# A change to a kernel

A Trainium2 kernel in raw Bass. Each change is traced through the code before it is run; then its result is given, and at the end why.

## The inputs

From the reference program:

~~~python
D_MODEL = 2048
BATCH = 1
SEQ = 256
DEPTH = 1
ATTN_WIDTH = D_MODEL // 2
SSM_WIDTH = D_MODEL - ATTN_WIDTH
HEAD_DIM = 128
N_HEADS = ATTN_WIDTH // HEAD_DIM
ROT_DIM = HEAD_DIM // 4
ROPE_THETA = 500000.0
DILATED_PATTERNS = ((128, 1), (512, 4), (2048, 16))
ATT_BLOCK = 128
SSM_GROUP = 16
N_SSM_GROUPS = SSM_WIDTH // SSM_GROUP
SSM_STATE = 64
DT_MIN = 1e-3
DT_MAX = 1e-1
D_FF = -(-8 * D_MODEL // (3 * 256)) * 256
IN_WIDTH = 3 * ATTN_WIDTH + SSM_WIDTH
RMS_EPS = 1e-6
N_MEM = 256
LRU_WIDTH = D_MODEL
LRU_BLOCKS = 16
LRU_BLOCK_DIM = LRU_WIDTH // LRU_BLOCKS
CONV_WIDTH = 4
LRU_C = 8.0
N_Q_HEADS = 16
N_KV_HEADS = 4
Q_GROUP = N_Q_HEADS // N_KV_HEADS
WINDOW = 128
BLOCK = 128
N_X_HEADS = 4
X_HEAD_DIM = D_MODEL // N_X_HEADS
D_FF_2 = 4 * D_MODEL
N_BRANCH = 3
ROPE_THETA_2 = 10000.0
EPS = 1e-6
SPLITS = (LRU_WIDTH, LRU_WIDTH, N_Q_HEADS * HEAD_DIM, N_KV_HEADS * HEAD_DIM,
          N_KV_HEADS * HEAD_DIM, N_X_HEADS * X_HEAD_DIM, N_BRANCH * D_MODEL)
def setup_inputs(seed=0):
    out = dict(first_inputs(seed))
    for name, value in second_inputs(seed + 1).items():
        if name != "x":
            out[name + "_2"] = value
    return out
def setup_inputs(seed=0):
    import zlib
    import numpy as np
    out = dict(_drawn_inputs(seed))
    spreads = {}
    factors = {'norm1_g': 5.095,
     'a_re': 200.0,
     'log_dt': 2.679,
     'b_re': 12.067,
     'b_im': 12.04,
     'c_re': 11.556,
     'c_im': 12.088,
     'b_glu': 8.0,
     'norm2_g': 2.972,
     'norm_mem_2': 6.925,
     'br_f_2': 200.0,
     'bi_f_2': 190.862,
     'br_b_2': 200.0,
     'bi_b_2': 193.295,
     'attn_sink_2': 176.576,
     'conv_b_2': 8.0,
     'wr_f_2': 4.773,
     'wi_f_2': 2.736,
     'wr_b_2': 4.746,
     'wi_b_2': 2.699,
     'a_im': 3.06,
     'w_br_attn_2': 3.225}
    for name, (base, spread) in spreads.items():
        noise = np.random.default_rng([zlib.crc32(name.encode()), seed]).standard_normal(out[name].shape)
        drawn = base * np.exp(spread * noise) if base else spread * noise
        out[name] = __import__('jax').numpy.asarray(drawn.astype(out[name].dtype))
    for name, factor in factors.items():
        out[name] = (out[name] * factor).astype(out[name].dtype)
    return out
~~~

## The kernel

This version passes the check below. Parts that the changes do not touch are left out, as marked.

~~~python
import math
from contextlib import ExitStack
import numpy as np
import concourse.bass as bass
from concourse import mybir
D = 2048
T = 256
P = 128
KT = D // P
AW = 1024
HD = 128
H1 = AW // HD
# ... lines 13 to 19 left out
SLOTS = 8
RING = 4
LAG = 3
# ... lines 23 to 52 left out
def wait(eng, sem, value):
    if not isinstance(value, int) or value > 0:
        eng.wait_ge(sem, value)
# ... lines 56 to 62 left out
        self.first = Gemm.bodies_before
# ... lines 64 to 77 left out
def program(nc, A, out):
    f32, f32r, i32 = mybir.dt.float32, mybir.dt.float32r, mybir.dt.int32
    ACT, ALU, AX = mybir.ActivationFunctionType, mybir.AluOpType, mybir.AxisListType
# ... lines 81 to 91 left out
        up, down = A[f"w_gu{c}"], A[f"w_dn{c}"]
# ... lines 93 to 98 left out
    out2 = Gemm(A["w_out2"], 4, unroll=2)
    ffn2 = [(Gemm(A[f"w_up{c}"], 4), Gemm(A[f"w_down{c}"], 4, unroll=2)) for c in range(4)]
# ... lines 101 to 103 left out
    with ctx:
        def sb(name, shape, dt=f32):
            return ctx.enter_context(nc.sbuf_tensor(name, shape, dt))
        def sem(name):
            return ctx.enter_context(nc.semaphore(name))
        RAW = sb("weights", [P, RING, UNITS * GC])
        HI = sb("weights_hi", [P, RING, UNITS * GC], f32r)
        LO = sb("weights_lo", [P, RING, UNITS * GC], f32r)
        XS = sb("x_parts", [P, KT, 2, T], f32r)
        XH, XL = XS[:, :, 0, :], XS[:, :, 1, :]
# ... lines 114 to 117 left out
        Q2 = sb("late", [P, 4096])
        WK = sb("work", [P, 4096])
        vecs = sb("vecs", [P, NVEC])
        ident = sb("ident", [P, P])
# ... lines 122 to 127 left out
        acc = sb("squares", [P, 2, T])
        small = sb("small", [P, 24, 32])
        consts = sb("consts", [P, 4])
        in_parts = sb("in_parts", [96, 2, 2 * T], f32r)
        row_sums = sb("row_sums", [P, 2, 4])
        row_sums2 = sb("row_sums2", [P, 2, 4])
        row_cols = sb("row_cols", [P, 8])
        gate_rows = sb("gate_rows", [P, 2, 512])
        bias_row = sb("bias_row", [P, 512])
        def vec(name, a=0, n=None):
            start, size = VEC[name]
            n = size - a if n is None else n
            return vecs[:, start + a:start + a + n] if isinstance(a, int) else vecs[:, bass.ds(a + start, n)]
# ... lines 141 to 157 left out
        h_rows = H[:, :, :].rearrange("p a t -> p (a t)").rearrange("p (n d) -> p n d", n=2)
        hg_rows = Q2[:, :].rearrange("p (n d) -> p n d", n=2)
        final_row = ZP[:, KT:KT + UT, :].rearrange("p a t -> p (a t)")
        y_rows = ZP[:, 0:KT, :].rearrange("p a t -> p (a t)").rearrange("p (n d) -> p n d", n=2)
        yg_rows = ZP[:, KT:2 * KT, :].rearrange("p a t -> p (a t)").rearrange("p (n d) -> p n d", n=2)
        post_rows = [view(wk, 0, [D]), view(wk, D, [D])]
# ... lines 164 to 194 left out
        GP = ctx.enter_context(nc.psum_tensor("gemm_psum", [P, 4, 512], f32))
        bank_a = ctx.enter_context(nc.psum_tensor("bank_a", [P, 2, T], f32))
        bank_s = ctx.enter_context(nc.psum_tensor("bank_s", [P, 2, T], f32))
        bank_b = ctx.enter_context(nc.psum_tensor("bank_b", [P, 2, T], f32))
        bank_y = ctx.enter_context(nc.psum_tensor("bank_y", [P, 2, T], f32))
# ... lines 200 to 202 left out
        evac = [sem(f"evac{n}") for n in range(2)]
# ... lines 204 to 212 left out
        hi_done, lo_done, mm_done = sem("hi_done"), sem("lo_done"), sem("mm_done")
# ... lines 214 to 232 left out
        x_final, yh_done, yl_done, gated = sem("x_final"), sem("yh_done"), sem("yl_done"), sem("gated")
# ... lines 234 to 238 left out
        pre_hi, pre_lo, up_sq, up_hi = sem("pre_hi"), sem("pre_lo"), sem("up_sq"), sem("up_hi")
        up_lo = sem("up_lo")
        half_done, scaled, silu_scaled = sem("half_done"), sem("scaled"), sem("silu_scaled")
        ones_set = sem("ones_set")
# ... lines 243 to 249 stand in the diff
        def parts_loaded(eng, q, i):
            wait(eng, bu_done, q(4, i - 1))
            step = in_scratch[ix(q()), 32 * i:32 * i + 32]
            for p, segments in enumerate((slice(0, 3, 2), slice(1, 4, 2), slice(0, 4, 3))):
                eng.dma_start(in_parts[32 * p:32 * p + 32, i % 2, :].bitcast(f32).rearrange("r (s t) -> r s t", s=2),
# ... lines 255 to 257 left out
        def _(sp):
            sp.dma_start(vecs[:, :], A["vecs"]).then_inc(vecs_in, 16)
            first_tile = {in_qk: 0, in_v: 2, mem_k: 3, mem_v: 5}
            def next_parts(g, b, j):
                q, half = b.halved().plus(first_tile[g]), b.c % 2
# ... lines 263 to 270 left out
            for g in stages:
                if g is mem_k:
                    sp.wait_ge(late_out, 32)
                for b, _ in g.stretches(sp, peel=g in (in_u, in_qk, out_attn)):
                    for j in range(SLOTS):
# ... lines 276 to 278 left out
                        sp.dma_start(RAW[:, j % RING:j % RING + 1, 0:g.kt * GC],
                                     g.w[ix(b(2, j // UNITS)), j % UNITS].rearrange("a p n -> p a n"))\
                          .then_inc(raw_in[j % RING], 16)
# ... lines 282 to 289 left out
            for n in range(8):
                sp.wait_ge(x_final, n + 1)
                cols = slice(512 * (n % 4), 512 * (n % 4) + 512)
                sp.dma_start(out[:, n // 4, cols], h_rows[:, n // 4, cols]).then_inc(stored, 16)
            sp.wait_ge(stored, 16 * 8)
        @block.tensor
        def _(pe):
            def first_of(b):
                return isinstance(b(), int) and b() == 0
            def rows(g, b, j, operands, squared=False, rows_before=False):
                bank = 2 * (b.c % 2)
                wait(pe, lo_done, b(SLOTS, SLOTS * g.first + j + 1))
                if j == 0 and first_of(b.plus(-(b.c % 2))) and not rows_before:
                    pe.wait_ge(evac[b()], g.first)
                elif j == 0:
                    wait(pe, evac[0], b(1, g.first - 1))
# ... lines 306 to 311 stand in the diff
                    size = min(512 - at % 512, (j + 1) * g.kt * GC - at)
# ... lines 313 to 327 stand in the diff
                if j % UNITS == 0 and rows_before:
                    pe.wait_ge(evac[0], g.first - 1 + p)
                    pe.wait_ge(evac[1], g.first - 1 + p)
                elif j % UNITS == 0:
                    wait(pe, evac[p], b(1, g.first))
                xh, xl, off = operands
                for n in range(2):
                    for k in range(g.kt):
# ... lines 336 to 338 left out
                        if tokens_out:
                            cols = slice(k * GC, (k + 1) * GC)
                            wh, wl = HI[:, j % RING, cols], LO[:, j % RING, cols]
                            ah, al = xh[:, kk, n * P:(n + 1) * P], xl[:, kk, n * P:(n + 1) * P]
                            pe.matmul(o, ah, wh, start=first, stop=False)
                            pe.matmul(o, al, wh, start=False, stop=False)
                            mm = pe.matmul(o, ah, wl, start=False, stop=end)
                        else:
                            cols = slice(k * GC + n * P, k * GC + (n + 1) * P)
                            wh, wl = HI[:, j % RING, cols], LO[:, j % RING, cols]
                            pe.matmul(o, wh, xh[:, kk, :], start=first, stop=False)
                            pe.matmul(o, wh, xl[:, kk, :], start=False, stop=False)
                            mm = pe.matmul(o, wl, xh[:, kk, :], start=False, stop=end)
                mm.then_inc(mm_done, 1)
            def unit_pairs(g, b, j, rows_before):
# ... lines 354 to 360 left out
                for n in range(2):
                    for k in range(g.kt):
                        kk = (j % UNITS) * g.kt + k
                        first, end = j % UNITS == 0 and k == 0, j % UNITS == UNITS - 1 and k == g.kt - 1
                        cols = slice(k * GC + n * P, k * GC + (n + 1) * P)
# ... lines 366 to 600 left out
            def memory(slot, b):
# ... lines 602 to 617 left out
                if slot == 5 and half == 1:
                    wait(pe, pt_copied, h(1, HEADS + 1))
                    for d in range(4):
                        bank = (bank_b, bank_y)[d // 2]
                        for kt in range(2):
                            mm = pe.matmul(bank[:, d % 2, :], mv[:, 2 * (d // 2) + kt, (d % 2) * P:(d % 2 + 1) * P],
                                           m_probs_t[:, kt, :], start=kt == 0, stop=kt == 1)
                    mm.then_inc(pv_done, 1)
            def merged_turn(c):
# ... lines 627 to 629 left out
                for t in range(4):
                    bank = ((bank_a, bank_s), (bank_b, bank_y))[c % 2][t // 2]
                    for n in range(2):
                        mm = pe.transpose(bank[:, t % 2, n * P:(n + 1) * P], merged[:, n, (4 * c + t) * P:(4 * c + t + 1) * P],
                                          ident[:, :])
                mm.then_inc(merged_turned, 1)
            for n, g in enumerate(branches):
                for b, _ in g.stretches(pe, peel=True):
                    for j in range(SLOTS):
# ... lines 639 to 650 left out
                        rows(g, b, j, u if b.c % 2 else x, rows_before=n > 0)
            for b, _ in out2.stretches(pe, peel=True):
                for j in range(SLOTS):
                    if b() == 0 and j == 4:
# ... lines 655 to 682 stand in the diff
                                pe.wait_ge(z_diag, 1)
                                pe.wait_ge(pre_lo, 4)
                                pe.matmul(bank_a[:, 0, :], ones[:, :], rms[:, 1, :], start=True, stop=True).then_inc(z_row, 1)
                        unit_pairs(up, b, j, rows_before=first_of(b))
                for b, _ in down.stretches(pe, peel=True):
# ... lines 688 to 708 stand in the diff
            return events, At(None, 0, g.bodies - 1)
        @block.scalar
        def _(act):
            links = [0]
            def link(ins):
                links[0] += 1
                ins.then_inc(act_link, 1)
                act.wait_ge(act_link, links[0])
            def upper(g, b, j):
                wait(act, raw_in[j % RING], b(32, 32 * g.first + 16 * (j // RING) + 16))
                wait(act, mm_done, b(SLOTS, SLOTS * g.first + j - RING + 1))
# ... lines 720 to 729 left out
            def nothing(slot, b):
# ... lines 731 to 905 left out
            def row_square(source, sums, n, b, count):
                act.wait_ge(h_sq, count)
                act.activation(acc[:, :, :].rearrange("p a t -> p (a t)"), source[:, n, 512 * b:512 * b + 512], ACT.Square,
                               accum_out=sums[:, n, b:b + 1]).then_inc(h_sq, 1)
# ... lines 910 to 929 left out
                def f(slot, b):
                    if slot == 0 and first == 0 and isinstance(b(), int) and b() == 0:
                        act.wait_ge(h_summed, 1)
                        act.activation(row_cols[:, 2:4], row_cols[:, 0:2], ACT.Sqrt, scale=1.0 / D, bias=consts[:, 0:1]).then_inc(h_root, 1)
                    if slot == 1 and not (isinstance(b(), int) and b() == 0):
                        gated_upper(b.before(), first)
                    if slot in (3, 7):
                        half_out(g, b, slot, ZP[:, 8:10, :])
                    if slot == 5:
                        wait(act, scaled, b(1, first + 1))
                        act.activation(ZP[:, 4:6, :], ZP[:, 2:4, :], ACT.Silu).then_inc(silu_done, 1)
                return f
            def down_after(up, first, events):
                def f(slot, b):
                    if slot == 1 and isinstance(b(), int) and b() == 0:
                        gated_upper(At(None, 0, up.bodies - 1), first)
                    events(slot, b)
# ... lines 947 to 963 left out
            def lru_constants():
                link(act.activation(small[:, 0, :], vec("lam"), ACT.Abs))
                act.activation(small[:, 1, :], small[:, 0, :], ACT.Exp, scale=-1.0).then_inc(lam_exp, 1)
            done = 0
            for n, (up, down) in enumerate(ffn1):
                late = stream(act, up, upper, late, up_events(up, done), tail=last_residual_hi if n == 0 else None)
                late = stream(act, down, upper, late, down_after(up, done, last_down_events if n == 2 else nothing),
                              tail=(second_constants, lru_constants, None)[n])
                done += up.bodies
            def last_block_hi():
                residual_hi(3, 4, "mix_pre")
            def block_roots(slot):
                if slot == 0:
# ... lines 977 to 984 stand in the diff
            def gelu_gate(b):
                wait(act, evac[0], b(1, lru_gate.first))
                wait(act, evac[1], b(1, lru_gate.first))
                t = gr[:, ix(b(4, -4), 4), :]
                act.activation(t, t, ACT.Gelu_apprx_tanh).then_inc(gr_done, 1)
            def lru(slot, b, before):
                c = b.plus(before)
# ... lines 992 to 1087 left out
                def f():
                    if n == 0:
                        act.wait_ge(oh_done, H1 + 15)
                    if n == 1:
                        act.wait_ge(oh_done, HEADS + 4)
                    act.wait_ge(mm_done, SLOTS * (branches[n].first + 8))
                    for c in range(3 if n == 0 else 4):
                        upper_chunk(src, hi, c)
                return f
            def merged_chunk(c):
                act.wait_ge(merged_turned, c + 1)
                for t in range(2):
                    bank = ((bank_a, bank_s), (bank_b, bank_y))[c % 2][t]
                    ins = act.activation(XH[:, 4 * c + 2 * t:4 * c + 2 * t + 2, :], bank[:, :, :], ACT.Copy)
                ins.then_inc(op_hi, 1)
            def branch_events(n):
                def f(slot, b):
                    if n == 0:
                        local(slot, b)
                    if n == 1:
                        if isinstance(b(), int) and b() == 0:
                            local(slot, At(None, 0, 8))
                            if slot == 3:
                                act.wait_ge(oh_done, HEADS)
                                upper_chunk(q_late, UH, 3)
                        memory(slot, b)
                    gates(n, slot, b)
                    if n == 2 and b() == 7 and slot in (0, 2, 4):
                        act.wait_ge(mm_done, SLOTS * (branches[2].first + 7))
                        merged_chunk(slot // 2)
                return f
# ... lines 1119 to 1161 stand in the diff
                if slot == 2:
                    act.wait_ge(z_sq, 2)
                    act.activation(row_cols[:, 6:8], row_cols[:, 4:6], ACT.Sqrt, scale=1.0 / D, bias=consts[:, 0:1]).then_inc(z_root, 1)
            def squared_upper(b, p, first):
                wait(act, scaled, b(2, done + first + p + 1))
                act.activation(up_square, up_space, ACT.Square).then_inc(up_sq, 1)
                wait(act, up_sq, b(2, first + p + 1))
                act.activation(UH[:, ix(b(4, 2 * p), 2), :], up_square, ACT.Copy).then_inc(up_hi, 1)
            def up2_events(g, first):
                def f(slot, b):
                    if slot < 3 and first == 0 and isinstance(b(), int) and b() == 0:
                        sum_squares(slot)
                    if slot == 2 and not (isinstance(b(), int) and b() == 0):
                        squared_upper(b.before(), 1, first)
                    if slot in (3, 7):
                        half_out(g, b, slot, up_half)
                    if slot == 6:
                        squared_upper(b, 0, first)
                return f
            def down2_after(first, events):
                def f(slot, b):
                    if slot == 2 and isinstance(b(), int) and b() == 0:
                        squared_upper(At(None, 0, 3), 1, first)
# ... lines 1185 to 1195 stand in the diff
            def link(ins):
                links[0] += 1
                ins.then_inc(dve_link, 1)
                dve.wait_ge(dve_link, links[0])
            def lower(g, b, j):
                wait(dve, hi_done, b(SLOTS, SLOTS * g.first + j + 1))
                cols = slice(0, g.kt * GC)
                dve.tensor_tensor(LO[:, j % RING, cols], RAW[:, j % RING, cols], HI[:, j % RING, cols].bitcast(f32),
                                  ALU.subtract).then_inc(lo_done, 1)
            def taken(g, b, slot):
                wait(dve, mm_done, b(SLOTS, SLOTS * g.first + slot + 1))
# ... lines 1207 to 1216 left out
            def lower_and_x(g, b, j):
                if b() == 0 and j < 4:
                    dve.wait_ge(x_in[j], 16)
                    dve.wait_ge(xh_done, j + 1)
                    for k in range(4 * j, 4 * j + 4):
                        ins = dve.scalar_tensor_tensor(XL[:, k, :], H[:, k, :], vec("norm1", k, 1), XH[:, k, :].bitcast(f32),
# ... lines 1223 to 1420 left out
            def body_taken(g, b):
                wait(dve, mm_done, SLOTS * (g.first + b() + 1))
                return GP[:, 2 * (b() % 2):2 * (b() % 2) + 2, :], slice(512 * b(), 512 * b() + 512)
# ... lines 1424 to 1507 left out
                def f(slot, b):
                    early = first == 0 and isinstance(b(), int) and b() == 0
                    if early and slot < 2:
                        second_norm(slot)
                    if slot == 0 and not (isinstance(b(), int) and b() == 0):
                        product(g, b.before(), first)
                    if slot == 2 and not (isinstance(b(), int) and b() == 0):
                        gated_lower(b.before(), first)
                    if slot in (3, 7):
                        halves_added(b, slot, 2 * first, ZP[:, 2 + slot - 3:4 + slot - 3, :], ZP[:, 8:10, :])
                    if slot == 4:
                        if early:
                            spread_copied(2)
                        wait(dve, evac[0], b(1, g.first + 1))
                        dve.tensor_tensor(ZP[:, 2:4, :], ZP[:, 2:4, :], row(rms[:, 0, :]), ALU.mult).then_inc(scaled, 1)
                    if slot == 6:
                        wait(dve, silu_done, b(1, first + 1))
                        dve.tensor_tensor(ZP[:, 4:6, :], ZP[:, 4:6, :], row(rms[:, 0, :]), ALU.mult).then_inc(silu_scaled, 1)
                return f
            def down_events(up, g, first):
                def f(slot, b):
                    if isinstance(b(), int) and b() == 0:
                        last_of_up(slot, up, first)
                    if slot == 7:
                        residual_summed(g, b)
# ... lines 1533 to 1583 left out
            done = 0
            for n, (up, down) in enumerate(ffn1):
                late = stream(dve, up, lower, late, up_events(up, done), tail=last_residual_lower if n == 0 else None)
                late = stream(dve, down, lower, late, last_down_events if n == 2 else down_events(up, down, done),
                              tail=(second_constants, lru_constants, None)[n])
# ... lines 1589 to 1591 left out
            def block_norms(slot):
                if slot == 0:
                    dve.wait_ge(h_sq, 24)
                    dve.tensor_reduce(row_cols[:, 0:2], row_sums[:, :, :], AX.X, ALU.add)
                    link(dve.tensor_reduce(row_cols[:, 4:6], row_sums2[:, :, :], AX.X, ALU.add))
                    dve.memset(small[:, 23, 4:5], 0.0).then_inc(h_summed, 1)
                if slot == 1:
# ... lines 1599 to 1607 stand in the diff
                if slot == 3:
                    spread_copied(3)
                    dve.memset(small[:, 23, 5:6], 0.0).then_inc(row_copied, 2)
            def lru_in_events(slot, b):
# ... lines 1612 to 1615 left out
            def lru(slot, b, before):
                c = b.plus(before)
                if slot == 0:
                    for n in range(2):
                        src = xr[:, ix(c(2, n)), :].rearrange("p a t -> p (a t)")
# ... lines 1621 to 1624 left out
                        dve.tensor_scalar(v, src, tap(1), vec("conv_b", c(2, n), 1), ALU.mult, ALU.add).then_inc(conv_step, 1)
                        wait(dve, conv_step, c(6, 3 * n + 1))
                        dve.scalar_tensor_tensor(v[:, 1:T], src[:, 0:T - 1], tap(0), v[:, 1:T], ALU.mult, ALU.add).then_inc(conv_step, 1)
                        wait(dve, conv_step, c(6, 3 * n + 2))
                        dve.scalar_tensor_tensor(v[:, 0:T - 1], src[:, 1:T], tap(2), v[:, 0:T - 1], ALU.mult, ALU.add).then_inc(conv_step, 1)
                        wait(dve, conv_step, c(6, 3 * n + 3))
                        dve.scalar_tensor_tensor(v[:, 0:T - 2], src[:, 2:T], tap(3), v[:, 0:T - 2], ALU.mult, ALU.add).then_inc(conv_done, 1)
# ... lines 1632 to 1727 left out
            def gates(n, slot, b, last=False):
# ... lines 1729 to 1745 left out
                if slot == (1 if last else 5) and b.c % 2 and n > 0:
# ... lines 1747 to 1749 left out
                    ins = dve.tensor_tensor(m, m, gate_rows[:, :, :], ALU.add)
# ... lines 1751 to 1753 left out
                def f(slot, b):
                    if n == 0:
                        local(slot, b)
                    if n == 1:
                        if isinstance(b(), int) and b() == 0:
                            local_end(slot, At(None, 0, 8))
                            if slot == 3:
                                lower_chunk(0, q_late, UH, UL, 3)
                        memory(slot, b)
                    gates(n, slot, b)
                    if n == 2 and b() == 7 and slot in (0, 2, 4):
                        merged_lower(slot // 2)
                return f
            def lower_chunk(n, src, hi, lo, c):
                dve.wait_ge(op_hi, 4 * n + c + 1)
                t = slice(4 * c, 4 * c + 4)
                dve.tensor_tensor(lo[:, t, :], src[:, t, :], hi[:, t, :].bitcast(f32), ALU.subtract).then_inc(op_lo, 1)
            def operand(n, src, hi, lo):
                def f():
                    for c in range(3 if n == 0 else 4):
                        lower_chunk(n, src, hi, lo, c)
                return f
            def merged_lower(c):
                dve.wait_ge(op_hi, 8 + c + 1)
                for t in range(2):
                    bank = ((bank_a, bank_s), (bank_b, bank_y))[c % 2][t]
                    k = slice(4 * c + 2 * t, 4 * c + 2 * t + 2)
                    ins = dve.tensor_tensor(XL[:, k, :], bank[:, :, :], XH[:, k, :].bitcast(f32), ALU.subtract)
                ins.then_inc(op_lo, 1)
            def out2_events(slot, b):
                if b() == 0:
# ... lines 1785 to 1791 stand in the diff
                    for n in range(2):
# ... lines 1793 to 1823 stand in the diff
                ins.then_inc(pre_lo, 1)
            def sum_root():
                dve.wait_ge(z_root, 1)
                link(dve.reciprocal(row_cols[:, 6:8], row_cols[:, 6:8]))
                for n in range(2):
                    ins = dve.tensor_tensor(rms[:, 1, n * P:(n + 1) * P], ident[:, :], row_cols[:, 6 + n:7 + n].to_broadcast([P, P]), ALU.mult)
                ins.then_inc(z_diag, 1)
            def up2_events(g, first):
                def f(slot, b):
                    if slot == 2 and first == 0 and isinstance(b(), int) and b() == 0:
                        sum_root()
                    if slot == 1 and not (isinstance(b(), int) and b() == 0):
                        clipped(g, b.before(), 1)
                    if slot == 3 and not (isinstance(b(), int) and b() == 0):
                        squared_lower(b.before(), 1, first)
                    if slot in (3, 7):
                        halves_added(b, slot, 2 * done + first, up_space, up_half)
                    if slot == 4 and first == 0 and isinstance(b(), int) and b() == 0:
                        dve.wait_ge(z_row, 1)
                        link(dve.tensor_copy(rms[:, 0, :], bank_a[:, 0, :]))
                    if slot == 5:
                        clipped(g, b, 0)
                    if slot == 7:
                        squared_lower(b, 0, first)
                return f
# ... lines 1849 to 1855 left out
            def down2_events(g, n, up):
                def f(slot, b):
                    if slot == 1 and isinstance(b(), int) and b() == 0:
                        clipped(up, At(None, 0, 3), 1)
# ... lines 1860 to 1878 stand in the diff
            late = stream(dve, lru_gate, lower, late, lru_gate_events)
            late = stream(dve, in_q2, lower, late, q2_events)
            late = stream(dve, in_k2, lower, late, k2_events)
            late = stream(dve, in_v2, lower, late, v2_events)
            late = stream(dve, in_qm, lower, late, qm_events)
            dve.wait_ge(mask2_in, 16)
            late = stream(dve, branches[0], lower, late, branch_events(0))
            late = stream(dve, branches[1], lower, late, branch_events(1), tail=operand(0, q_late, UH, UL))
# ... lines 1887 to 1899 stand in the diff
            def link(ins):
                links[0] += 1
                ins.then_inc(pool_link, 1)
                pool.wait_ge(pool_link, links[0])
            pool.dma_start(c_stage[:, :, :], A["c_re_im"][0]).then_inc(cs_in, 16)
            pool.memset(consts[:, 2:3], MAGIC)
            link(pool.memset(ones[:, :], 1.0))
            pool.memset(small[:, 23, 8:9], 0.0).then_inc(ones_set, 1)
            def cycles(s):
                pool.tensor_tensor(fcyc, steps[:, :], small[:, 6, ix(s())].to_broadcast([P, T]), ALU.mult).then_inc(cyc_half, 1)
                wait(pool, cyc_half, s(1, 1))
                pool.tensor_tensor(kcyc, fcyc, consts[:, 2:3].to_broadcast([P, T]), ALU.add).then_inc(cyc_done, 1)
# ... lines 1912 to 2041 left out
    cols = []
# ... lines 2043 to 2065 left out
    count = sum(((k <= q) & ((q - k) % d == 0) & (q - k <= w)).astype(np.float32) for w, d in ((128, 1), (512, 4), (2048, 16)))
# ... lines 2067 to 2091 left out
~~~

## The check

Each version is built for the chip and then run in the instruction-level simulator with its race detector on. The run must end, and the outputs must be finite and agree with the reference within bounds. A version can fail by a data race, a semaphore race, a deadlock, NaN or inf, wrong values, a read of memory that it has not written, or a refusal by the build. The simulator fills memory that was never written with NaN and refuses most reads of bytes that still belong to an earlier tile.

## Change 1, to the kernel above

~~~diff
--- before.py
+++ after.py
@@ -243,7 +243,7 @@
         x_rows_in, final_in, rows_in, y_sq = sem("x_rows_in"), sem("final_in"), sem("rows_in"), sem("y_sq")
         h_sq, hg_done, res_turned, h_summed = sem("h_sq"), sem("hg_done"), sem("res_turned"), sem("h_summed")
         h_root, row_diag, row_spread, h_scaled = sem("h_root"), sem("row_diag"), sem("row_spread"), sem("h_scaled")
-        mix_var, mix_root, row_copied = sem("mix_var"), sem("mix_root"), sem("row_copied")
+        first_half, row_copied = sem("first_half"), sem("row_copied")
         y_summed, y_root, z_done, z_turned = sem("y_summed"), sem("y_root"), sem("z_done"), sem("z_turned")
         bias_in, merged_turned = sem("bias_in"), sem("merged_turned")
         z_sq, z_root, z_diag, z_row = sem("z_sq"), sem("z_root"), sem("z_diag"), sem("z_row")
@@ -306,6 +306,10 @@
                     wait(pe, evac[1], b(1, g.first - 1))
                     if squared and b() >= 2:
                         pe.wait_ge(y_sq, 2 * b() - 2)
+                for n in range(2):
+                    mm = rows_half(g, bank, j, n, operands)
+                mm.then_inc(mm_done, 1)
+            def rows_half(g, bank, j, n, operands):
                 xh, xl, off = operands
                 pieces, at = [], j * g.kt * GC
                 while at < (j + 1) * g.kt * GC:
@@ -313,15 +317,22 @@
                     pieces.append((at // 512, at % 512, size, at - j * g.kt * GC))
                     at += size
                 last = SLOTS * g.kt * GC // 512 - 1
-                for n in range(2):
-                    for k, col0, size, src in pieces:
-                        wh, wl = HI[:, j % RING, src:src + size], LO[:, j % RING, src:src + size]
-                        ah, al = xh[:, off + k, n * P:(n + 1) * P], xl[:, off + k, n * P:(n + 1) * P]
-                        o = GP[:, bank + n, col0:col0 + size]
-                        pe.matmul(o, ah, wh, start=k == 0, stop=False)
-                        pe.matmul(o, al, wh, start=False, stop=False)
-                        mm = pe.matmul(o, ah, wl, start=False, stop=k == last)
-                mm.then_inc(mm_done, 1)
+                for k, col0, size, src in pieces:
+                    wh, wl = HI[:, j % RING, src:src + size], LO[:, j % RING, src:src + size]
+                    ah, al = xh[:, off + k, n * P:(n + 1) * P], xl[:, off + k, n * P:(n + 1) * P]
+                    o = GP[:, bank + n, col0:col0 + size]
+                    pe.matmul(o, ah, wh, start=k == 0, stop=False)
+                    pe.matmul(o, al, wh, start=False, stop=False)
+                    mm = pe.matmul(o, ah, wl, start=False, stop=k == last)
+                return mm
+            def rows_by_half(g, b, j0, operands):
+                bank = 2 * (b.c % 2)
+                for j in range(j0, SLOTS):
+                    wait(pe, lo_done, b(SLOTS, SLOTS * g.first + j + 1))
+                    mm = rows_half(g, bank, j, 0, operands)
+                mm.then_inc(first_half, 1)
+                for j in range(j0, SLOTS):
+                    rows_half(g, bank, j, 1, operands).then_inc(mm_done, 1)
             def units(g, b, j, operands, tokens_out=False, rows_before=False):
                 p = j // UNITS
                 wait(pe, lo_done, b(SLOTS, SLOTS * g.first + j + 1))
@@ -655,28 +666,34 @@
                         merged_turn(3)
                     if b() == 0 and j % 2 == 0:
                         pe.wait_ge(op_lo, 8 + j // 2 + 1)
-                    rows(out2, b, j, x, squared=True, rows_before=True)
-            def sum_turned(c):
-                pe.wait_ge(z_done, c + 1)
-                if c == 3:
-                    pe.wait_ge(pre_lo, 1)
+                    if not (b() == 3 and j >= 6):
+                        rows(out2, b, j, x, squared=True, rows_before=True)
+                    elif j == 6:
+                        rows_by_half(out2, b, 6, x)
+            def sum_turned(c, n):
+                pe.wait_ge(z_done, 4 * n + c + 1)
                 for t in range(4):
                     bank = sum_banks[c][t // 2]
-                    for n in range(2):
-                        mm = pe.transpose(bank[:, t % 2, n * P:(n + 1) * P],
-                                          h_rows[:, n, (4 * c + t) * P:(4 * c + t + 1) * P], ident[:, :])
-                mm.then_inc(z_turned, 1)
+                    mm = pe.transpose(bank[:, t % 2, n * P:(n + 1) * P],
+                                      h_rows[:, n, (4 * c + t) * P:(4 * c + t + 1) * P], ident[:, :])
+                    if n == 1 and t % 2:
+                        mm.then_inc(z_turned, 1)
             for n, (up, down) in enumerate(ffn2):
                 for b, _ in up.stretches(pe, peel=True):
                     for j in range(SLOTS):
                         if n == 0 and first_of(b):
                             if j == 0:
-                                pe.wait_ge(y_sq, 8)
+                                for half in range(2):
+                                    for c in range(2):
+                                        sum_turned(c, half)
+                            if j == 1:
+                                pe.wait_ge(evac[0], up.first)
                                 pe.wait_ge(evac[1], up.first)
-                                for c in range(3):
-                                    sum_turned(c)
-                            if j == 1:
-                                sum_turned(3)
+                            if j == 2:
+                                pe.wait_ge(pre_lo, 1)
+                            if j in (1, 2):
+                                for half in range(2):
+                                    sum_turned(j + 1, half)
                             if j < 4:
                                 pe.wait_ge(pre_lo, j + 1)
                             if j == 7:
@@ -688,21 +705,28 @@
                     for j in range(SLOTS):
                         if b() == 0:
                             pe.wait_ge(up_lo, 8 * n + j + 1)
-                        rows(down, b, j, u)
+                        if not (n == 3 and b() == 3 and j >= 4):
+                            rows(down, b, j, u)
+                        elif j == 4:
+                            rows_by_half(down, b, 4, u)
         def body_before(b, n):
             if isinstance(b(), int) and b() == 0:
                 return (At(None, 0, 7), n - 1) if n else None
             return b.before(), n
-        def stream(eng, g, split, late, events, tail=None):
+        def stream(eng, g, split, late, events, tail=None, tail_splits=False):
             for b, _ in g.stretches(eng, peel=True):
                 for j in range(SLOTS):
-                    split(g, b, j)
+                    within = tail_splits and j == LAG - 1 and isinstance(b(), int) and b() == 0
+                    if not within:
+                        split(g, b, j)
                     if j >= LAG:
                         events(j - LAG, b)
                     elif isinstance(b(), int) and b() == 0:
                         if late:
                             late[0](SLOTS - LAG + j, late[1])
-                        if j == LAG - 1 and tail:
+                        if within:
+                            tail(lambda: split(g, b, j))
+                        elif j == LAG - 1 and tail:
                             tail()
                     else:
                         events(SLOTS - LAG + j, b.before())
@@ -977,8 +1001,8 @@
                     act.wait_ge(h_summed, 2)
                     act.activation(row_cols[:, 2:4], row_cols[:, 0:2], ACT.Sqrt, scale=1.0 / D, bias=consts[:, 0:1]).then_inc(h_root, 1)
                 if slot == 1:
-                    act.wait_ge(mix_var, 1)
-                    act.activation(row_cols[:, 6:8], row_cols[:, 4:6], ACT.Sqrt, scale=1.0 / D, bias=consts[:, 0:1]).then_inc(mix_root, 1)
+                    act.wait_ge(h_summed, 3)
+                    act.activation(row_cols[:, 6:8], row_cols[:, 4:6], ACT.Sqrt, scale=1.0 / D, bias=consts[:, 0:1]).then_inc(h_root, 1)
                 if slot in (3, 4):
                     n = slot - 3
                     act.activation(h_rows[:, n, :], hg_rows[:, n, :], ACT.Copy, scale=row_cols[:, 2 + n:3 + n]).then_inc(h_scaled, 1)
@@ -1119,43 +1143,55 @@
             late = stream(act, branches[0], upper, late, branch_events(0))
             late = stream(act, branches[1], upper, late, branch_events(1), tail=operand(0, q_late, UH))
             late = stream(act, branches[2], upper, late, branch_events(2), tail=operand(1, qm, UH))
-            def squares_of(g, source, before):
-                def f(slot, b):
-                    if g is out2 and slot == 2 and b() == 0:
-                        merged_chunk(3)
-                    if g is out2 and slot == 5 and b() == 3:
-                        act.activation(row_cols[:, 2:3], consts[:, 0:1], ACT.Sqrt, bias=consts[:, 0:1])
-                    if slot == 7:
-                        for done, n in enumerate((1, 0) if g is out2 else (0, 1)):
-                            src = source(b, n)
-                            wait(act, y_sq, before + 2 * b() + done)
-                            act.activation(acc[:, :, :].rearrange("p a t -> p (a t)"), src, ACT.Square,
-                                           accum_out=row_sums[:, n, b():b() + 1]).then_inc(y_sq, 1)
-                return f
+            def half_square(source, n, b, count):
+                wait(act, y_sq, count)
+                act.activation(acc[:, :, :].rearrange("p a t -> p (a t)"), source(b, n), ACT.Square,
+                               accum_out=row_sums[:, n, b():b() + 1]).then_inc(y_sq, 1)
+            def row_root(stage, n):
+                act.wait_ge(y_summed, 2 * stage + n + 1)
+                act.activation(row_cols[:, 2 + n:3 + n], row_cols[:, n:n + 1], ACT.Sqrt, scale=1.0 / D, bias=consts[:, 0:1])\
+                   .then_inc(y_root, 1)
+            def out2_squares(slot, b):
+                if slot == 2 and b() == 0:
+                    merged_chunk(3)
+                if slot == 5 and b() == 3:
+                    act.activation(row_cols[:, 2:3], consts[:, 0:1], ACT.Sqrt, bias=consts[:, 0:1])
+                if slot == 6 and b() == 3:
+                    act.wait_ge(first_half, 1)
+                    half_square(in_bank, 0, b, 6)
+                    row_root(0, 0)
+                    act.wait_ge(mm_done, SLOTS * (out2.first + 4))
+                    half_square(in_bank, 1, b, 7)
+                    row_root(0, 1)
+                if slot == 7 and b() < 3:
+                    act.wait_ge(mm_done, SLOTS * (out2.first + b() + 1))
+                    half_square(in_bank, 1, b, 2 * b())
+                    act.wait_ge(evac[0], out2.first + b() + 1)
+                    half_square(in_bank, 0, b, 2 * b() + 1)
+            def last_squares(slot, b):
+                if slot == 7:
+                    for n in range(2):
+                        act.wait_ge(evac[n], ffn2[3][1].first + b() + 1)
+                        half_square(in_rows, n, b, 8 + 2 * b() + n)
+                        if b() == 3:
+                            row_root(1, n)
             def in_bank(b, n):
-                if n == 1:
-                    act.wait_ge(mm_done, SLOTS * (out2.first + b() + 1))
-                else:
-                    act.wait_ge(evac[0], out2.first + b() + 1)
                 return GP[:, 2 * (b() % 2) + n, :]
             def in_rows(b, n):
-                act.wait_ge(evac[n], ffn2[3][1].first + b() + 1)
                 return y_rows[:, n, 512 * b():512 * b() + 512]
-            late = stream(act, out2, upper, late, squares_of(out2, in_bank, 0))
-            def row_root(n):
-                act.wait_ge(y_summed, n + 1)
-                act.activation(row_cols[:, 2:4], row_cols[:, 0:2], ACT.Sqrt, scale=1.0 / D, bias=consts[:, 0:1]).then_inc(y_root, 1)
-            def mixed():
-                row_root(0)
+            late = stream(act, out2, upper, late, out2_squares)
+            def mixed(split):
                 for c in range(4):
-                    act.wait_ge(z_turned, c + 1)
+                    if c == 2:
+                        split()
                     for t in range(4):
+                        act.wait_ge(z_turned, 2 * c + t // 2 + 1)
                         bank = sum_banks[c][t // 2]
-                        ins = act.activation(XH[:, 4 * c + t, :], bank[:, t % 2, :], ACT.Copy, scale=vec("mlp_pre", 4 * c + t, 1))
-                    ins.then_inc(pre_hi, 1)
+                        act.activation(XH[:, 4 * c + t, :], bank[:, t % 2, :], ACT.Copy, scale=vec("mlp_pre", 4 * c + t, 1))\
+                           .then_inc(pre_hi, 1)
             def sum_squares(slot):
                 if slot < 2:
-                    act.wait_ge(z_done, 4)
+                    act.wait_ge(z_done, 8)
                     act.wait_ge(pre_lo, 4)
                     act.activation(yg_rows[:, slot, :], h_rows[:, slot, :], ACT.Square, accum_out=row_cols[:, 4 + slot:5 + slot])\
                        .then_inc(z_sq, 1)
@@ -1185,11 +1221,10 @@
                     events(slot, b)
                 return f
             for n, (up, down) in enumerate(ffn2):
-                late = stream(act, up, upper, late, up2_events(up, 8 * n), tail=mixed if n == 0 else None)
-                late = stream(act, down, upper, late, down2_after(8 * n, squares_of(down, in_rows, 8) if n == 3 else nothing))
+                late = stream(act, up, upper, late, up2_events(up, 8 * n), tail=mixed if n == 0 else None, tail_splits=n == 0)
+                late = stream(act, down, upper, late, down2_after(8 * n, last_squares if n == 3 else nothing))
             for slot in range(SLOTS - LAG, SLOTS):
                 late[0](slot, late[1])
-            row_root(1)
         @block.vector
         def _(dve):
             links = [0]
@@ -1599,9 +1634,9 @@
                     dve.wait_ge(h_root, 2)
                     link(dve.reciprocal(row_cols[:, 2:4], row_cols[:, 2:4]))
                     tt(row_cols[:, 4:6], row_cols[:, 4:6], row_cols[:, 2:4], ALU.mult)
-                    dve.tensor_tensor(row_cols[:, 4:6], row_cols[:, 4:6], row_cols[:, 2:4], ALU.mult).then_inc(mix_var, 1)
+                    dve.tensor_tensor(row_cols[:, 4:6], row_cols[:, 4:6], row_cols[:, 2:4], ALU.mult).then_inc(h_summed, 1)
                 if slot == 2:
-                    dve.wait_ge(mix_root, 1)
+                    dve.wait_ge(h_root, 3)
                     link(dve.reciprocal(row_cols[:, 6:8], row_cols[:, 6:8]))
                     tt(rms_col[:, 0, :], row_cols[:, 6:8], row_cols[:, 2:4], ALU.mult)
                     diagonal(rms_col[:, 0, :]).then_inc(row_diag, 1)
@@ -1785,7 +1820,7 @@
                     gates(3, slot, b, last=True)
                     if slot == 2:
                         merged_lower(3)
-                if slot == 7:
+                if slot == 7 and b() < 3:
                     o, cols = body_taken(out2, b)
                     if b() == 0:
                         dve.wait_ge(rows_in, 32)
@@ -1793,31 +1828,41 @@
                         if n == 1:
                             dve.wait_ge(y_sq, 2 * b() + 1)
                         dve.tensor_tensor(yg_rows[:, n, cols], o[:, n, :], post_rows[0][:, cols], ALU.mult).then_inc(evac[n], 1)
-            def row_root(n):
-                dve.wait_ge(y_sq, 8 * n + 8)
-                dve.tensor_reduce(row_cols[:, 0:2], row_sums[:, :, :], AX.X, ALU.add).then_inc(y_summed, 1)
-                dve.wait_ge(y_root, n + 1)
-                link(dve.reciprocal(row_cols[:, 2:4], row_cols[:, 2:4]))
+                if slot == 6 and b() == 3:
+                    dve.wait_ge(h_scaled, 2)
+                    for n in range(2):
+                        row_sum(0, n)
+                        dve.tensor_tensor(yg_rows[:, n, 1536:2048], GP[:, 2 + n, :], post_rows[0][:, 1536:2048], ALU.mult)\
+                           .then_inc(evac[n], 1)
+                        row_root(0, n)
+                        if n == 0:
+                            for c in range(4):
+                                row_chunk(c, 0)
+            def row_sum(stage, n):
+                dve.wait_ge(y_sq, 8 * stage + 7 + n)
+                dve.tensor_reduce(row_cols[:, n:n + 1], row_sums[:, n, :], AX.X, ALU.add).then_inc(y_summed, 1)
+            def row_root(stage, n):
+                dve.wait_ge(y_root, 2 * stage + n + 1)
+                link(dve.reciprocal(row_cols[:, 2 + n:3 + n], row_cols[:, 2 + n:3 + n]))
             def residual_added(n, cols):
                 return dve.scalar_tensor_tensor(h_rows[:, n, cols], yg_rows[:, n, cols], row_cols[:, 2 + n:3 + n], h_rows[:, n, cols],
                                                 ALU.mult, ALU.add)
-            def row_chunk(c):
-                for n in range(2):
-                    ins = residual_added(n, slice(512 * c, 512 * c + 512))
-                ins.then_inc(z_done, 1)
-            def mixed():
-                dve.wait_ge(h_scaled, 2)
-                row_root(0)
-                for c in (0, 1, 2):
-                    row_chunk(c)
+            def row_chunk(c, n):
+                residual_added(n, slice(512 * c, 512 * c + 512)).then_inc(z_done, 1)
+            def mixed(split):
+                row_chunk(0, 1)
+                row_chunk(1, 1)
                 sum_lower(0)
-                row_chunk(3)
-                for c in (1, 2, 3):
-                    sum_lower(c)
+                row_chunk(2, 1)
+                sum_lower(1)
+                split()
+                row_chunk(3, 1)
+                sum_lower(2)
+                sum_lower(3)
             def sum_lower(c):
-                dve.wait_ge(pre_hi, c + 1)
                 for t in range(4):
                     k = 4 * c + t
+                    dve.wait_ge(pre_hi, 4 * c + 2 * (t // 2) + 2)
                     bank = sum_banks[c][t // 2]
                     ins = dve.scalar_tensor_tensor(XL[:, k, :], bank[:, t % 2, :], vec("mlp_pre", k, 1), XH[:, k, :].bitcast(f32),
                                                    ALU.mult, ALU.subtract)
@@ -1860,19 +1905,29 @@
                     if slot == 3 and isinstance(b(), int) and b() == 0:
                         squared_lower(At(None, 0, 3), 1, 8 * n)
                     if slot == 7:
-                        o, cols = body_taken(g, b)
-                        y = y_rows[:, :, cols]
+                        cols = slice(512 * b(), 512 * b() + 512)
+                        y, gained = y_rows[:, :, cols], yg_rows[:, :, cols]
                         for t in range(2):
+                            if n == 3 and b() == 3 and t == 0:
+                                dve.wait_ge(first_half, 2)
+                            else:
+                                dve.wait_ge(mm_done, SLOTS * (g.first + b() + 1))
+                            o = GP[:, 2 * (b() % 2) + t, :]
                             if n == 0:
-                                dve.tensor_copy(y[:, t, :], o[:, t, :]).then_inc(evac[t], 1)
+                                dve.tensor_copy(y[:, t, :], o).then_inc(evac[t], 1)
                             else:
-                                dve.tensor_tensor(y[:, t, :], y[:, t, :], o[:, t, :], ALU.add).then_inc(evac[t], 1)
-                        if n == 3:
-                            if b() == 0:
-                                dve.wait_ge(z_sq, 2)
-                            for t in range(2):
+                                dve.tensor_tensor(y[:, t, :], y[:, t, :], o, ALU.add).then_inc(evac[t], 1)
+                            if n == 3:
+                                if b() == 0 and t == 0:
+                                    dve.wait_ge(z_sq, 2)
                                 dve.wait_ge(evac[t], g.first + b() + 1)
-                                ins = dve.tensor_tensor(yg_rows[:, t, cols], y[:, t, :], post_rows[1][:, cols], ALU.mult)
+                                ins = dve.tensor_tensor(gained[:, t, :], y[:, t, :], post_rows[1][:, cols], ALU.mult)
+                                if b() == 3:
+                                    row_sum(1, t)
+                                    row_root(1, t)
+                                    for c in range(4):
+                                        residual_added(t, slice(512 * c, 512 * c + 512)).then_inc(x_final, 1)
+                        if n == 3 and b() < 3:
                             link(ins)
                 return f
             late = stream(dve, lru_in, lower, late, lru_in_events, tail=last_block_lower)
@@ -1887,13 +1942,10 @@
             late = stream(dve, branches[2], lower, late, branch_events(2), tail=operand(1, qm, UH, UL))
             late = stream(dve, out2, lower, late, out2_events)
             for n, (up, down) in enumerate(ffn2):
-                late = stream(dve, up, lower, late, up2_events(up, 8 * n), tail=mixed if n == 0 else None)
+                late = stream(dve, up, lower, late, up2_events(up, 8 * n), tail=mixed if n == 0 else None, tail_splits=n == 0)
                 late = stream(dve, down, lower, late, down2_events(down, n, up))
             for slot in range(SLOTS - LAG, SLOTS):
                 late[0](slot, late[1])
-            row_root(1)
-            for n in range(8):
-                residual_added(n // 4, slice(512 * (n % 4), 512 * (n % 4) + 512)).then_inc(x_final, 1)
         @block.gpsimd
         def _(pool):
             links = [0]
~~~

### Trace

1. Hunks in order.
- Semaphores: `mix_var, mix_root` go and `first_half` comes.
- PE `rows`: the body moves to `rows_half`, and `rows_by_half` is new (GP banks 2, 3; `lo_done`, `mm_done`, `first_half`).
- PE out2 body 3 runs tiles 6 and 7 by half. `sum_turned(c, n)` is per half (`z_done` to 8, `z_turned` to 8), the `y_sq` wait goes, an `evac[0]` wait comes, and the `evac[1]`/`pre_lo` waits move.
- PE last down body runs tiles 4..7 by half.
- `stream`: `tail_splits` hands the split of tile 2 to the tail.
- ACT `block_roots`: `h_summed` 3 and `h_root` replace the mix pair.
- ACT: squares, `row_root(stage, n)`, `mixed(split)`, `z_done` 8, and the final `row_root` removed.
- DVE: the mirrored changes to `block_norms`, `out2_events`, row sums, `mixed`, `sum_lower`, `down2_events` and the removed tail.

2. `h_summed`/`h_root`. ACT waits `h_summed` 1 in ffn1 and 2 in block slot 0. DVE's product in slot 1 makes it 3, and ACT waits 3. `h_root` goes 1, 2, 3 and DVE waits 2, then 3. DVE alone increments the first and ACT alone the second, so no wait can be met by another increment. Closed.

3. `rows_half` arithmetic. `start=k == 0` and `stop=k == last` act per bank `bank + n`. Running half 0 of tiles 6, 7 before half 1 keeps each bank's k order. The halves sit in GP banks 2 and 3, so the start flag of one does not clear the bits of the other. The evac waits of `rows` sit under `j == 0`, so starting at j0 = 6 or 4 loses none.

4. Does `rows_by_half` starve the ring of four? Out2 needs `lo_done` of tiles 6 and 7 before tile 6's `mm_done`. ACT's `upper` for tile 7 waits for tile 3 done (7 - 4 + 1 = 4 tiles), which holds. In the last down body, tiles 4..7 fill all four slots, and tile 7 again needs only tile 3. ACT and DVE events at j = 4..7 are slots 1..4 of body 3, which wait for nothing there. SP's own load waits are left out.

5. Out2 body 3 on ACT and DVE. Slot 6 runs after split 1 of `up`. Split 1 needs out2 tile 5 done, which precedes the half run.
- ACT: `first_half` 1, then square of bank 2 at `y_sq` 6, making 7.
- DVE: `row_sum(0, 0)` waits 7, reduces, `y_summed` 1, then multiplies bank 2 (`evac[0]`).
- ACT: `row_root(0, 0)` on `y_summed` 1 gives `y_root` 1. DVE takes the reciprocal under `link`, and four `row_chunk(c, 0)` make `z_done` 4.
- ACT: all 8 `mm_done`, square of bank 3, `y_sq` 8. DVE waits 8, and so on.

ACT finishes with each bank before DVE reads it, and while bank 2 is read PE writes only bank 3. No bank conflict. Earlier bodies keep order n = 1, then n = 0, with counts 2b and 2b + 1.

6. Same-engine read: `row_chunk(3, 0)` reads `yg_rows[:, 0, 1536:2048]`, written by the multiply, whose `evac` DVE does not wait on. Stale? The linked reciprocal stands between, with a wait on its completion. The Trainium skill says a semaphore removes the stale read, and the wait on the reciprocal's completion covers the earlier multiply on the same queue, so this closes.

7. `row_cols` columns. DVE's half 0 residual reads column 2 and ACT's `row_root(0, 1)` writes column 3; the slices are disjoint. Stage 1 rewrites columns 0..3: ACT waited `z_done` 8 in `sum_squares` and DVE waited `y_root`, so old readers are finished. `row_sums` is rewritten in stage 1 only after ACT waited `y_summed` 2.

8. PE's first `up` body. At j = 0: `sum_turned` for (0,0), (1,0), (0,1), (1,1) waits `z_done` 1, 2, 5, 6. `z_done` 4 comes from DVE's slot 6, and 5, 6 come first in `mixed`, before any wait on PE. The old `wait_ge(y_sq, 8)` is gone: does `unit_pairs` j = 0 overwrite GP banks still being squared? `z_done` 5 follows `row_sum(0, 1)`, which waited `y_sq` 8, so the squares are finished.

9. Banks of the transposes. `sum_banks` is defined in left-out lines. The old code placed chunks 0..2 after the evac waits, and chunk 3 after `pre_lo` 1, which is consistent with chunk 3 reusing chunk 0's banks and chunk 2 in GP. New chunk 2 stands after both `evac` waits at j = 1, and chunk 3 after `pre_lo` 1 at j = 2. Were chunk 1 in GP, its half 0 would precede `evac[1]`; printed lines do not show that. `bank_a`..`bank_y` were released by `op_lo` 12 at out2 body 0, j = 6.

10. Deadlock walk through `mixed`.
- ACT chunks 0, 1 need `z_turned` 1..4, from PE j = 0. DVE `sum_lower(0)` needs `pre_hi` 2, 4; then `z_done` 7; `sum_lower(1)` needs `pre_hi` 6, 8.
- PE unit 0 needs `lo_done` of tile 0 and `pre_lo` 1, both present. At j = 1, chunk 2 needs `z_done` 7, giving `z_turned` 6; unit 1 needs `pre_lo` 2.
- ACT `split()` makes `hi_done` of tile 2, needing its load and out2 tile 6. DVE `split()` follows, then `z_done` 8.
- PE j = 2 turns chunk 3 (`z_turned` 8), then needs `pre_lo` 3: `sum_lower(2)` waits `pre_hi` 10, 12 from ACT chunk 2. `sum_lower(3)` needs 14, 16.

Every wait is met. Tile 2 is split exactly once, since `within` skips the normal call.

11. Is a bank read by ACT and DVE together? `z_turned` 2c + t//2 + 1 rises at n = 1, odd t, so the whole bank is written. `sum_lower` waits `pre_hi` 4c + 2(t//2) + 2, both ACT reads of that bank. Closed. XH is rewritten after transposes queued behind all out2 matmuls; matmuls finish in program order on that engine.

12. Last down body. DVE t = 0 waits `first_half` 2, adds from bank 2 while PE writes bank 3, `evac[0]`, waits it, writes `gained`. ACT squares at count 14, `y_sq` 15; `row_sum(1, 0)` waits 8 + 7 = 15; `y_summed` 3; ACT waits 2 + 0 + 1 = 3; `y_root` 3. Half 1 gives 16, 4, 4. Earlier `gained` pieces are linked, and the last is covered by the linked reciprocal. `x_final` rises half 0 first, matching `n // 4` in SP's stores. Totals reach 8.

13. Operands: the reduce of `[P, 4]` to `[P, 1]` and the one-column Sqrt are ordinary, and each Vector op has at most one PSUM input.

14. The riskiest new access is chunks 0 and 1 being transposed before the out2 evac waits; the moved `pe.wait_ge(evac[1], up.first)` ahead of chunk 2 and `op_lo` 12 support it, subject to the unseen `sum_banks`. Counts, bank orders and the wait cycle all close, so the forecast is a pass.

Verdict before the run: it passes the check (chance of passing: 82 in 100).

### Result

The version passed the check.

## Why change 1 passed

A near version failed with a data race:

~~~text
PsumBankConflict: PSUM bank conflict (core 0): DVE READ(bank_a) and the earlier Activation READ(bank_a) both use PSUM bank 4, partitions 0-31, and nothing orders them: the earlier instruction is Activation instruction #1574 and engine DVE is only synchronized with Activation instructions through #1573.
Prior Instruction I-19997 : ACT Activation wait:S[z_turned]>=1 out=[dt.float32r@x_parts_set+512:[[8192, 128], [1, 256]]] in=[dt.float32@bank_a_set+256:[[512, 128], [1, 256]], 0, dt.float32@vecs_set+97:[[433, 128], [1, 1]], 0] func=ActivationFunctionType.Copy  update:S[pre_hi]++1
[cut]
~~~

From that version to this one:

~~~diff
--- before.py
+++ after.py
@@ -1144,5 +1144,5 @@
             late = stream(act, branches[1], upper, late, branch_events(1), tail=operand(0, q_late, UH))
             late = stream(act, branches[2], upper, late, branch_events(2), tail=operand(1, qm, UH))
-            def row_square(source, n, b, count):
+            def half_square(source, n, b, count):
                 wait(act, y_sq, count)
                 act.activation(acc[:, :, :].rearrange("p a t -> p (a t)"), source(b, n), ACT.Square,
@@ -1159,19 +1159,19 @@
                 if slot == 6 and b() == 3:
                     act.wait_ge(first_half, 1)
-                    row_square(in_bank, 0, b, 6)
+                    half_square(in_bank, 0, b, 6)
                     row_root(0, 0)
                     act.wait_ge(mm_done, SLOTS * (out2.first + 4))
-                    row_square(in_bank, 1, b, 7)
+                    half_square(in_bank, 1, b, 7)
                     row_root(0, 1)
                 if slot == 7 and b() < 3:
                     act.wait_ge(mm_done, SLOTS * (out2.first + b() + 1))
-                    row_square(in_bank, 1, b, 2 * b())
+                    half_square(in_bank, 1, b, 2 * b())
                     act.wait_ge(evac[0], out2.first + b() + 1)
-                    row_square(in_bank, 0, b, 2 * b() + 1)
+                    half_square(in_bank, 0, b, 2 * b() + 1)
             def last_squares(slot, b):
                 if slot == 7:
                     for n in range(2):
                         act.wait_ge(evac[n], ffn2[3][1].first + b() + 1)
-                        row_square(in_rows, n, b, 8 + 2 * b() + n)
+                        half_square(in_rows, n, b, 8 + 2 * b() + n)
                         if b() == 3:
                             row_root(1, n)
@@ -1863,5 +1863,5 @@
                 for t in range(4):
                     k = 4 * c + t
-                    dve.wait_ge(pre_hi, k + 1)
+                    dve.wait_ge(pre_hi, 4 * c + 2 * (t // 2) + 2)
                     bank = sum_banks[c][t // 2]
                     ins = dve.scalar_tensor_tensor(XL[:, k, :], bank[:, t % 2, :], vec("mlp_pre", k, 1), XH[:, k, :].bitcast(f32),
~~~

The easiest place to break is `bank_a` during the hand-off from ACT to DVE. The old kernel raised `pre_hi` once per chunk and `sum_lower` waited `pre_hi, c + 1`, so ACT had read both of a chunk's banks. The change raises `pre_hi` after every quarter, and two quarters share one bank. `dve.wait_ge(pre_hi, 4 * c + 2 * (t // 2) + 2)` keeps DVE out until both ACT reads are done: 2 for the first bank of chunk 0, 4 for the second.

The near version waited `k + 1`. At k = 0 the value 1 releases DVE while ACT still reads the other half. The message shows this: the prior ACT Copy reads `bank_a_set+256`, the t = 1 half, under `S[z_turned]>=1`, and DVE was synchronized only through Activation instruction #1573, not #1574. The DVE reader is likely the t = 0 subtraction.

The message gives the rule: unordered accesses by two engines to one PSUM bank and partition range conflict, even two reads. The Trainium skill's PSUM page agrees and reports the hardware error `PSUM_COLLISION` for ScalarE-read with VectorE-read. The near version on a chip: not run. The `row_square` rename does not touch this wait.

The trace in hindsight. Step 11 decided it: it quotes the `pre_hi` formula and states that both ACT reads of a bank come first, which is exactly what the near version lacked.

Recounted and right: `z_done` 1, 2, 5, 6 then 7 and 8; `pre_hi` 2, 4 up to 14, 16; `y_sq` 7, 8, 15, 16; `x_final` 8.

Step 12 is loose where it says "Earlier `gained` pieces are linked": `link(ins)` runs after the t loop, so per body only the t = 1 piece is linked; the t = 0 piece stands earlier on the same in-order queue.

Step 9 is loose on the old code's "evac waits": before chunks 0..2 it waited `y_sq` 8 and `evac[1]`, and `evac[0]` by way of these. Step 9 also rested on the unseen `sum_banks`; the pass settles for the simulator that the early transposes hit no bank still in use. Step 4 left the loads on SP open, and the pass closes that too.

To carry over. When a semaphore is raised per slice instead of per chunk, check that the consumer on another engine waits for the last slice in each PSUM bank, not just its own slice, since even two reads of one bank conflict.
